# A change to a kernel

A Trainium2 kernel in raw Bass. Each change is traced through the code before it is run; then its result is given, and at the end why.

## The inputs

From the reference program:

~~~python
D_MODEL = 1024
BATCH = 1
SEQ = 256
DEPTH = 2
GRID_W = 64
CTX_LEN = 256
EPS = 1e-6
A_HEADS = 4
A_HEAD_DIM = 128
A_WIDTH = A_HEADS * A_HEAD_DIM
SHORT_CONV_W = 5
DELTA_CHUNK = 64
B_Q_HEADS = 8
B_KV_HEADS = 2
B_HEAD_DIM = 64
B_GROUP = B_Q_HEADS // B_KV_HEADS
B_WIDTH = B_Q_HEADS * B_HEAD_DIM
B_KV_WIDTH = B_KV_HEADS * B_HEAD_DIM
ROPE_AXIS_PAIRS = B_HEAD_DIM // 4
ROPE_THETA = 10000.0
Q_BLOCK = 128
OFF_Z_A = 3 * A_WIDTH
OFF_BA_A = OFF_Z_A + A_WIDTH
OFF_Q_B = OFF_BA_A + 4 * A_HEADS
OFF_K_B = OFF_Q_B + B_WIDTH
OFF_V_B = OFF_K_B + B_KV_WIDTH
HYB_IN_WIDTH = OFF_V_B + B_KV_WIDTH
MIX_WIDTH = A_WIDTH + B_WIDTH
CONF_WIDTH = D_MODEL
CONF_KERNEL = 31
FFN_HIDDEN = ((8 * D_MODEL + 3 * 256 - 1) // (3 * 256)) * 256
N_EVEN = (DEPTH + 1) // 2
N_ODD = DEPTH // 2
F32 = jnp.float32
DEPTH_2 = 1
CHUNK = 64
S5_WIDTH = 512
S5_GROUP = 16
S5_GROUPS = S5_WIDTH // S5_GROUP
S5_STATE = 64
CONV_WIDTH = 512
CONV_K = 3
ATTN_HEADS = 8
HEAD_DIM = 64
N_BRANCH = 3
def setup_inputs(seed=0):
    out = dict(first_inputs(seed))
    for name, value in second_inputs(seed + 1).items():
        if name != "x":
            out[name + "_2"] = value
    return out
def setup_inputs(seed=0):
    import zlib
    import numpy as np
    out = dict(_drawn_inputs(seed))
    spreads = {}
    factors = {'hyb_out_norm': 9.218,
     'hyb_q_norm': 8.0,
     'hyb_k_norm': 8.0,
     'conf_b_in': 6.629,
     'conf_dw_b': 4.382,
     'conf_ln_b': 7.177,
     'conf_b_out': 4.943,
     'b_gate_2': 8.0,
     's5_a_re_2': 64.0,
     's5_a_im_2': 34.496,
     's5_log_dt_2': 37.712,
     's5_b_re_2': 46.912,
     's5_b_im_2': 48.6,
     's5_c_re_2': 48.84,
     's5_c_im_2': 48.08}
    for name, (base, spread) in spreads.items():
        noise = np.random.default_rng([zlib.crc32(name.encode()), seed]).standard_normal(out[name].shape)
        drawn = base * np.exp(spread * noise) if base else spread * noise
        out[name] = __import__('jax').numpy.asarray(drawn.astype(out[name].dtype))
    for name, factor in factors.items():
        out[name] = (out[name] * factor).astype(out[name].dtype)
    return out
~~~

## The kernel

This version passes the check below. Parts that the changes do not touch are left out, as marked.

~~~python
from contextlib import ExitStack
import numpy as np
import concourse.bass as bass
from concourse import mybir
F32 = mybir.dt.float32
BF16 = mybir.dt.bfloat16
ALU = mybir.AluOpType
ACT = mybir.ActivationFunctionType
AXX = mybir.AxisListType.X
P = 128
D = 1024
T = 256
KT = D // P
# ... lines 14 to 20 left out
FFN_H = 2816
NF = FFN_H // P
NF2 = 4 * D // P
HYB_T = 1296
HYB_TC = HYB_T // 4
# ... lines 26 to 28 left out
LEVELS = 7
# ... lines 30 to 32 left out
TWO_PI = float(2 * np.pi)
TWO_PI_PARTS = [6.28125, 0.0019350051879882812, float(2 * np.pi - 6.28125 - 0.0019350051879882812)]
ROUND = 12582912.0
# ... lines 36 to 55 stand in the diff
COLS = [
    ("cond", 16), ("b_mod", 96), ("g_mix_pre", 16), ("g_mix_post", 16), ("g_ffn_pre", 16),
    ("g_ffn_post", 16), ("conf_b_in", 16), ("conf_dw_w", 8 * CONF_K), ("conf_dw_b", 8),
    ("conf_ln_g", 8), ("conf_ln_b", 8), ("hyb_conv", 12 * CONV_A), ("g_pre_mix_2", 8),
# ... lines 60 to 62 left out
ROWS = [("a_log", 8), ("dt_bias", 8), ("b_f", 8), ("out_norm", HD), ("qk_norm", 640)]
CONSTS = [
    ("ident", P), ("ones", P), ("le", P), ("lt", P), ("ge", P), ("gt", P), ("neg_f", P),
    ("neg_b", P), ("levels", 2 * LEVELS * P), ("cos", TT * AHD), ("sin", TT * AHD), ("tvec", 32),
]
def offsets(table):
    at, out = 0, {}
    for name, n in table:
        out[name] = (at, n)
        at += n
    return out, at
COL_AT, NCOLS = offsets(COLS)
ROW_AT, NROWS = offsets(ROWS)
CONST_AT, NCONSTS = offsets(CONSTS)
# ... lines 77 to 103 left out
        self.engine, self.sem, self.n = engine, sem, 0
    def mark(self, ins):
        self.n += 1
        ins.then_inc(self.sem, 1)
# ... lines 108 to 112 left out
class Banks:
    def __init__(self):
        self.n = [0] * 8
    def take(self, bank):
        self.n[bank] += 1
        return bank, self.n[bank] - 1
    def turn(self, n, banks=(0, 1, 2, 3)):
        return [self.take(banks[i % len(banks)]) for i in range(n)]
BANKS = Banks()
USE = {}
def take_y(name):
# ... lines 124 to 130 stand in the diff
NATT = AH * TT
USE["att_s"] = BANKS.turn(NATT, (0, 1, 2))
# ... lines 133 to 136 left out
USE["gates"] = BANKS.take(6)
# ... lines 138 to 146 left out
for _s in range(4):
    for _d in range(2):
        if _s:
            USE["ks", _s, _d] = BANKS.take(_d)
    for _d in range(2):
        USE["vn", _s, _d] = BANKS.take(2 + _d)
        if _s >= 2:
            USE["os", _s, _d] = BANKS.take(4 + _d)
            USE["oi", _s, _d] = BANKS.take(6 + _d)
        if _s < 3:
            USE["ds", _s, _d] = BANKS.take(_d)
USE["y_t"] = BANKS.turn(2, (0, 1))
USE["row", 0] = BANKS.turn(2, (2, 3))
take_y(("y", 0))
USE["norm2"] = BANKS.turn(4)
# ... lines 162 to 167 stand in the diff
USE["row", 2] = BANKS.turn(2, (2, 3))
take_y(("y", 2))
USE["norm4"] = BANKS.turn(4)
USE["row", 3] = BANKS.turn(2, (0, 1))
USE["ffn1"] = BANKS.turn(NF)
# ... lines 173 to 177 left out
USE["cum"] = BANKS.take(6)
# ... lines 179 to 183 left out
for _b in range(4):
    USE["s5_y"].append(BANKS.take(6))
    USE["glu"].append(BANKS.take(7))
# ... lines 187 to 196 left out
DONE = []
CHUNKS_OF = {_name: _chunks for _name, _chunks, _ in STREAM}
# ... lines 199 to 206 stand in the diff
    elif _name == "hyb_t":
        _u = USE[_name][9 if _j == 3 else 2 * _j + 1]
    elif _name == "in_v":
        _u = USE[_name][2 * _j + 1]
    elif _name == "conf_i":
        _u = USE[_name][_j]
    elif _name == "branch":
        _u = USE[_name][4 * _j + 3]
    elif _j == _chunks - 1:
        _u = USE["y", {"hyb_o": 0, "ffn0": 1, "conf_o": 2, "ffn1": 3, "out2": 4, "ff": 5}[_name]][0]
    else:
        _u = None
    if _u is None:
        _used += 1
        DONE.append(("used", _used))
    else:
        DONE.append((_u[0], _u[1] + 1))
# ... lines 224 to 230 stand in the diff
            return ctx.enter_context(nc.sbuf_tensor(name, [P, n], dt))
        def sem(name):
            return ctx.enter_context(nc.semaphore(name))
        def view(t, at, *dims):
            n = int(np.prod(dims))
            v = t[:, at:at + n]
# ... lines 237 to 241 left out
        def bc_in(ap, n):
            return ap.unsqueeze(2).to_broadcast([ap.shape[0], ap.shape[1], n])
        def bc_out(ap, n):
            return ap.unsqueeze(1).to_broadcast([ap.shape[0], n, ap.shape[1]])
        ring = sb("ring", SLOTS * SLOT)
        h = view(sb("h", TT * D), 0, TT, D)
# ... lines 248 to 252 left out
        consts = sb("consts", NCONSTS)
        cols = sb("cols", NCOLS)
        rows = sb("rows", NROWS)
        rowbc = sb("rowbc", D)
        diag = sb("diag", D)
        arena = sb("arena", 16384)
# ... lines 259 to 266 left out
        mod_t = sb("mod", 2 * 96)
        ngain = view(sb("ngain", 7 * KT), 0, 7, KT)
        nshift = view(sb("nshift", 7 * KT), 0, 7, KT)
        pcol = view(sb("pcol", 6 * KT), 0, 6, KT)
        zeros = sb("zeros", 512, BF16)
        brow = tok_t[:, 0:D]
        psum = ctx.enter_context(nc.psum_tensor("psum", [P, 8 * 512], F32))
        def bank(use):
            b = use[0] if isinstance(use, tuple) else use
            return psum[:, 512 * b:512 * b + 512]
        Y = psum[:, 2048:4096].rearrange("p (t n) -> p t n", t=TT)
        def slot(c):
            s = c % SLOTS
            return ring[:, s * SLOT:(s + 1) * SLOT]
        def col(name):
            at, n = COL_AT[name]
            return cols[:, at:at + n]
        def row(name):
            at, n = ROW_AT[name]
            return rows[:, at:at + n]
        def const(name):
# ... lines 288 to 293 stand in the diff
        sin_t = const("sin").rearrange("p (t n) -> p t n", t=TT)
        modT = view(mod_t, 0, 2, 48, 2)
# ... lines 296 to 302 left out
        cv = view(arena, 0, 12, 2, T)
        cin = view(arena, 8192, 12, 2, T + 4)
# ... lines 305 to 307 left out
        qk = view(arena, 8192, TT, 640)
        rot_a = view(arena, 9472, TT, 640)
        rot_b = view(arena, 10752, TT, 640)
# ... lines 311 to 319 left out
        X = view(arena, 0, 8, 512)
        XT = view(arena, 4096, 8, 512)
# ... lines 322 to 350 left out
        cu = view(arena, 0, KT, T + CONF_K - 1)
        cc = view(arena, 2304, KT, T)
        csq = view(arena, 4352, KT, T)
        csig = view(arena, 6400, 2, T)
        crs = arena[:, 6912:6912 + T]
        cout = csq
        ring_ready = [sem(f"ring_ready{s}") for s in range(SLOTS)]
        ring_used = sem("ring_used")
        bank_full = [sem(f"bank_full{b}") for b in range(8)]
        bank_free = [sem(f"bank_free{b}") for b in range(8)]
        x_loaded, ctx_loaded = sem("x_loaded"), sem("ctx_loaded")
# ... lines 362 to 367 stand in the diff
        zeros_ready = sem("zeros_ready")
        margins = sem("margins")
        mod_ready = sem("mod_ready")
        norm_ss, norm_ms, norm_sd, norm_x = (sem(f"norm_{x}") for x in ("ss", "ms", "sd", "x"))
        post_ss, post_ms, post_sd = (sem(f"post_{x}") for x in ("ss", "ms", "sd"))
        h_ready = sem("h_ready")
# ... lines 374 to 436 left out
        def wait_free(pe, use):
            if use[1]:
                pe.wait_ge(bank_free[use[0]], use[1])
        def wait_full(eng, use):
            eng.wait_ge(bank_full[use[0]], use[1] + 1)
        def wait_read(eng, use):
            eng.wait_ge(bank_free[use[0]], use[1] + 1)
        def filled(ins, use):
            ins.then_inc(bank_full[use[0]], 1)
        def freed(ins, use):
            ins.then_inc(bank_free[use[0]], 1)
        @block.sync
        def _(sp):
            def load(c, name, j, i=0):
                width = w[name].shape[2]
                part = w[name][j, :, :] if isinstance(i, int) else \
                    w[name][bass.ds(j + i, 1), :, :].rearrange("a p n -> p (a n)")
                sp.dma_start(slot(c)[:, 0:width], part).then_inc(ring_ready[c % SLOTS], 16)
            def wait_used(c, i=0):
                if c >= SLOTS:
                    who, count = DONE[c - SLOTS]
                    if who in ("used", "sums"):
                        sp.wait_ge(ring_used if who == "used" else sums_ready, count + SLOTS * i)
                    else:
                        sp.wait_ge(bank_full[who], count + i)
# ... lines 462 to 468 stand in the diff
                    wait_used(c0 + j)
                    load(c0 + j, name, j)
                turns = (n - head) // SLOTS
                if turns > 1:
                    with sp.Fori(0, turns) as i:
                        for s in range(SLOTS):
                            wait_used(c0 + head + s, i)
                            load(c0 + head + s, name, head + s, SLOTS * i)
                    head += turns * SLOTS
                for j in range(head, n):
                    wait_used(c0 + j)
                    load(c0 + j, name, j)
            for t in range(TT):
                sp.wait_ge(h_ready, 10 + t + 1)
                sp.dma_start(out[t * P:(t + 1) * P, :], h[:, t, :]).then_inc(stored, 16)
            sp.wait_ge(stored, 16 * TT)
        @block.tensor
        def _(pe):
            mm = nc.tensor.matmul
            def wait_ring(c, i=0):
                pe.wait_ge(ring_ready[c % SLOTS], 16 * (c // SLOTS + 1) + 16 * i)
            def transposes(use, parts):
                wait_free(pe, use)
                for n, part in enumerate(parts):
                    last = nc.tensor.transpose(bank(use)[:, n * P:(n + 1) * P], part, ident)
                filled(last, use)
            def norm(i):
                pe.wait_ge(norm_x, 2 * (i + 1))
                src = ybuf if i == 0 else nrm
                for kp, use in enumerate(USE[f"norm{i}"]):
                    transposes(use, [src[:, t, k * P:(k + 1) * P]
                                     for k in (2 * kp, 2 * kp + 1) for t in range(TT)])
# ... lines 501 to 522 stand in the diff
            def feature_block(use, weights, rhs, out_at=0):
                for k in range(KT):
                    last = mm(bank(use)[:, out_at:out_at + rhs(k).shape[1]],
                              weights[:, k * P:(k + 1) * P], rhs(k), start=(k == 0), stop=(k == KT - 1))
                return last
            def row_bc(p):
                pe.wait_ge(diag_ready, p + 1)
                for half, use in enumerate(USE["row", p]):
                    wait_free(pe, use)
                    filled(mm(bank(use), ones, diag[:, half * 512:half * 512 + 512], start=True, stop=True), use)
# ... lines 533 to 539 left out
            def out_rows(c0, lhs, p, wait=None, bias=False):
                wait_y(p)
                if bias:
                    for t in range(TT):
                        for half in range(2):
                            mm(Y[:, t, half * 512:half * 512 + 512], ones[0:1, :],
                               brow[0:1, half * 512:half * 512 + 512], start=True, stop=False)
                for c in range(4):
                    wait_ring(c0 + c)
                    for kk in range(2):
# ... lines 550 to 552 left out
                        for t in range(TT):
                            for half in range(2):
                                at = kk * D + half * 512
                                last = mm(Y[:, t, half * 512:half * 512 + 512],
                                          lhs[:, k, t * P:(t + 1) * P], slot(c0 + c)[:, at:at + 512],
                                          start=(k == 0 and not bias), stop=(k == KT - 1))
                    if c < 3:
                        last.then_inc(ring_used, 1)
# ... lines 561 to 573 stand in the diff
                    else:
                        pe.wait_ge(bank_free[use[0]], use[1] + i)
                    last = feature_block(use, slot(c)[:, 0:D], lambda k: aT[:, k, 0:T])
# ... lines 577 to 583 stand in the diff
                            last = mm(Y[:, t, half * 512:half * 512 + 512], hT[:, parity, t * P:(t + 1) * P],
                                      slot(c)[:, at_out + half * 512:at_out + half * 512 + 512],
                                      start=False, stop=stop)
                    if stop:
                        filled(last, USE["y", p][0])
# ... lines 589 to 619 stand in the diff
            for c in range(4):
                wait_ring(CHUNK["hyb_f", c])
                for b in range(3):
                    use = USE["hyb_f"][3 * c + b]
                    wait_free(pe, use)
                    width = 2 * T if 3 * c + b < 8 else T
# ... lines 626 to 633 stand in the diff
                for tile in range(TT if c < 3 else 2 * TT):
                    use = next(uses)
                    wait_free(pe, use)
                    wt = slot(CHUNK["hyb_t", c])
                    for k in range(KT):
# ... lines 639 to 655 stand in the diff
                    q0 = 64 * (a % 2)
                    use = USE["att_s"][n]
                    wait_free(pe, use)
                    filled(mm(bank(use), qbT[q0:q0 + 64, a // 2, t * P:(t + 1) * P], kbT[q0:q0 + 64, :],
# ... lines 660 to 685 left out
            pe.wait_ge(mod_ready, 2)
# ... lines 687 to 689 left out
            for n in range(6):
                wait_read(pe, USE["to_tok"][n])
                src = ktok[:, n, :] if n < 4 else qtok[:, n - 4, :]
# ... lines 693 to 745 left out
            for s in range(4):
                for d in range(2):
                    st = ORDER[d][s]
                    if s:
                        wait_read(pe, USE["ds", s - 1, d])
# ... lines 751 to 766 left out
                for d in range(2):
                    st = ORDER[d][s]
                    wait_read(pe, USE["vn", s, d])
                    if s < 3:
                        pe.wait_ge(ktail_ready, 2 * s + d + 1)
                        use = USE["ds", s, d]
                        wait_free(pe, use)
                        filled(per_head(use, hs(kt_st, d), hs(vn_st, d)), use)
                    if s >= 2:
                        use = USE["oi", s, d]
                        wait_free(pe, use)
                        filled(per_head(use, hs(intraT, 2 * d + st), hs(vn_st, d)), use)
# ... lines 779 to 783 left out
                wait_read(pe, use)
            out_rows(FIRST["hyb_o"], yT, 0)
            norm(2)
# ... lines 787 to 792 stand in the diff
            for c in range(8):
                wait_ring(c0 + c)
                use = USE["conf_i"][c]
                wait_free(pe, use)
                feature_block(use, slot(c0 + c)[:, 0:D], lambda k: aT[:, k, 0:T])
                filled(feature_block(use, slot(c0 + c)[:, D:2 * D], lambda k: aT[:, k, 0:T], T), use)
            for n, src in enumerate((cc, csq)):
                use = USE["ln"][n]
                wait_free(pe, use)
                for k in range(KT):
                    pe.wait_ge((conv31, csq_done)[n], k + 1)
                    last = mm(bank(use)[:, 0:T], ones, src[:, k, :], start=(k == 0), stop=(k == KT - 1))
                filled(last, use)
            row_bc(2)
            pe.wait_ge(brow_loaded, 16)
            out_rows(FIRST["conf_o"], cout, 2, lambda k: pe.wait_ge(conf_out, k + 1), True)
# ... lines 809 to 928 left out
            for j in range(8):
# ... lines 930 to 932 left out
                at = (j % 2) * 12 * P
# ... lines 934 to 943 left out
            out_rows(FIRST["out2"], mT, 4, lambda k: pe.wait_ge(merged, k + 1))
# ... lines 945 to 949 left out
        def _(act):
            fn = nc.scalar.activation
            ch = Chain(act, act_c)
            act.dma_start(cols[:, :], cols_in).then_inc(cols_loaded, 16)
            act.dma_start(ybuf_t[:, :].rearrange("p (t n) -> p t n", t=TT), ctx_in.rearrange("(t p) n -> p t n", p=P)).then_inc(ctx_loaded, 16)
            act.dma_start(h, x_in.rearrange("(t p) n -> p t n", p=P)).then_inc(x_loaded, 16)
            act.dma_start(consts[:, :], consts_in).then_inc(consts_loaded, 16)
            act.dma_start(rows[:, :], rows_in).then_inc(rows_loaded, 16)
            act.wait_ge(cols_loaded, 16)
            fn(cond[:, :], col("cond"), ACT.Silu).then_inc(cond_ready, 1)
            def norm_stats(i):
                src = ybuf if i == 0 else h
                for t in range(TT):
# ... lines 963 to 966 left out
                    else:
                        act.wait_ge(h_ready, 2 * (i - 2) + t + 1)
# ... lines 969 to 972 left out
            def norm_evac(i):
                at = T if i == 0 else 0
# ... lines 975 to 994 left out
            def ffn(name, n, func, stage):
                uses = USE[name]
                def one(j, i=0):
                    act.wait_ge(bank_full[uses[j][0]], uses[j][1] + 1 + i)
                    if j >= 2:
                        act.wait_ge(bank_free[uses[j - 2][0]], uses[j - 2][1] + 1 + i)
                    fn(sg[:, j % 2, :], bank(uses[j])[:, 0:T], func).then_inc(act_on, 1)
                for j in range(2):
                    one(j)
                turns = (n - 2) // SLOTS
                with act.Fori(0, turns) as i:
                    for q in range(SLOTS):
                        one(2 + q, i)
                for j in range(2 + SLOTS * turns, n):
                    one(j)
            norm_stats(0)
            norm_stats(1)
            act.wait_ge(mod_ready, 1)
# ... lines 1013 to 1019 left out
            uses = iter(USE["hyb_t"])
            for c in range(4):
                for t in range(TT):
                    use = next(uses)
                    wait_full(act, use)
                    at = c * HYB_TC
# ... lines 1026 to 1039 left out
            act.wait_ge(bank_free[USE["hyb_t"][5][0]], USE["hyb_t"][5][1] + 1)
# ... lines 1041 to 1094 left out
            for n, use in enumerate(USE["to_feat"]):
                wait_full(act, use)
                dst = kT[:, n // 2, :, (n % 2) * P:(n % 2 + 1) * P] if n < 4 else qT[:, :, (n - 4) * P:(n - 3) * P]
# ... lines 1098 to 1121 left out
                wait_full(act, use)
                freed(fn(yT[:, 0:4, t * P:(t + 1) * P], bank(use).rearrange("p (a b) -> p a b", a=NH), ACT.Copy), use)
# ... lines 1124 to 1129 stand in the diff
            act.dma_start(arena[:, 15400:15912], glu_in).then_inc(late_loaded, 16)
            act.dma_start(arena[:, 12328:12840], b_in).then_inc(late_loaded, 16)
            act.dma_start(brow[0:1, :], b_out_in).then_inc(brow_loaded, 16)
# ... lines 1133 to 1138 stand in the diff
                wait_full(act, use)
                if c >= 2:
                    wait_read(act, USE["conf_i"][c - 2])
                fn(csig[:, c % 2, :], bank(use)[:, T:2 * T], ACT.Sigmoid,
                   bias=col("conf_b_in")[:, 8 + c:9 + c]).then_inc(csig_ready, 1)
            for k in range(KT):
# ... lines 1145 to 1148 left out
            for k in range(KT):
# ... lines 1150 to 1171 left out
            for b, use in enumerate(USE["in_a"]):
                wait_full(act, use)
                dst = (uT, q2T, k2T)[b // 4][:, b % 4, :]
# ... lines 1175 to 1232 left out
            for _ in filler:
# ... lines 1234 to 1242 left out
            ffn("ff", NF2, ACT.Relu, 4)
            post_stats(5)
        @block.vector
        def _(dve):
# ... lines 1247 to 1273 stand in the diff
                    for p, name in ((4, "g_post_mix_2"), (5, "g_post_mlp_2")):
# ... lines 1275 to 1293 stand in the diff
                        else:
                            ins = stt(dst, part, value, dst, ALU.mult, ALU.add)
                        if (k, n) == (KT - 1, len(todo) - 1):
                            ins.then_inc(sums_ready, 1)
                        else:
# ... lines 1299 to 1305 stand in the diff
            def norm_scale(i):
                dve.wait_ge(norm_ss, 2 * (i + 1))
                mean_eps(nms[:, 2 * i:2 * i + 2], nss[:, 2 * i:2 * i + 2], D).then_inc(norm_ms, 1)
                dve.wait_ge(norm_sd, i + 1)
                ch(v.reciprocal(nrs[:, 2 * i:2 * i + 2], nsd[:, 2 * i:2 * i + 2]))
                src, dst = (ybuf, ybuf) if i == 0 else (h, nrm)
                if i == 1:
                    dve.wait_ge(x_loaded, 16)
                for t in range(TT):
                    ts(dst[:, t, :], src[:, t, :], nrs[:, 2 * i + t:2 * i + t + 1], None, ALU.mult).then_inc(norm_x, 1)
            def norm_evac(i):
                at = T if i == 0 else 0
# ... lines 1318 to 1325 left out
            def row_diag(p):
                if p:
                    wait_full(dve, USE["row", p - 1][1])
                tt(view(diag, 0, KT, P), bc_out(ident, KT), bc_in(pcol[:, p, :], P), ALU.mult).then_inc(diag_ready, 1)
            def post(p):
                dve.wait_ge(post_ss, 2 * (p + 1))
                mean_eps(pms[:, 2 * p:2 * p + 2], pss[:, 2 * p:2 * p + 2], D).then_inc(post_ms, 1)
# ... lines 1333 to 1337 left out
                for t in range(TT):
                    last = stt(ybuf[:, t, :], Y[:, t, :], prs[:, 2 * p + t:2 * p + t + 1], rowbc[:, :], ALU.mult, ALU.mult)
                    if t == 0:
                        ch(last)
                    else:
# ... lines 1343 to 1349 stand in the diff
                    if j >= 2:
                        dve.wait_ge(ring_used, used + j - 1 + SLOTS * i)
# ... lines 1352 to 1378 stand in the diff
                for b in range(4 * grp, 4 * grp + 4):
                    wait_read(dve, USE["hyb_f"][b])
                    ch.mark(ts(cv[:, b, 0:n, :], cin[:, b, 0:n, 0:T], taps[:, b, 0:1], None, ALU.mult))
                for k in range(1, CONV_A):
                    ch.sync()
                    for b in range(4 * grp, 4 * grp + 4):
                        last = stt(cv[:, b, 0:n, :], cin[:, b, 0:n, k:k + T], taps[:, b, k:k + 1], cv[:, b, 0:n, :], ALU.mult, ALU.add)
# ... lines 1386 to 1395 stand in the diff
            ch.sync()
# ... lines 1397 to 1403 stand in the diff
                ts(att_p[:, n % 3, :], att_p[:, n % 3, :], att_inv[:, n:n + 1], None, ALU.mult).then_inc(att_norm, 1)
            for n in range(NATT):
# ... lines 1406 to 1420 left out
            for n in range(6):
                use = USE["to_tok"][n]
                dst = ktok[:, n, :] if n < 4 else qtok[:, n - 4, :]
# ... lines 1424 to 1462 left out
            for level in range(1, LEVELS):
                dst = X if level < LEVELS - 1 else XT
# ... lines 1465 to 1469 left out
            for s in range(4):
# ... lines 1471 to 1496 left out
                for d in range(2):
                    st = ORDER[d][s]
                    if s >= 2:
                        use = USE["os", s, d]
                        wait_full(dve, use)
                        dst = o_sum[:, st, :] if s == 2 else tmp_st[:, d, :]
# ... lines 1503 to 1519 left out
                tt(ymix[:, t, :], ymix[:, t, :], zgate[:, t, :], ALU.mult).then_inc(y_mixed, 1)
            post(0)
# ... lines 1522 to 1530 stand in the diff
            dww = col("conf_dw_w").rearrange("p (b k) -> p b k", k=CONF_K)
            for grp in range(4):
                pair = (2 * grp, 2 * grp + 1)
                for c in pair:
                    use = USE["conf_i"][c]
# ... lines 1536 to 1538 left out
                for c in pair:
                    wait_read(dve, USE["conf_i"][c])
# ... lines 1541 to 1624 left out
            for g2 in range(2):
                r = slice(64 * g2, 64 * g2 + 64)
                for part, (x, y, op) in enumerate(((w0, w1, ALU.subtract), (w2, w3, ALU.add))):
                    dst = bbd[r, part, :, :].rearrange("p a (q g e) -> p (a q) g e", q=4, g=2)[:, :, g2, :]
# ... lines 1629 to 1760 left out
        def _(pool):
# ... lines 1762 to 1773 left out
            for st in range(4):
                src = ptok[:, st, 768:784] if st < 2 else pctx[:, st - 2, 256:272]
                gp.tensor_copy(ba[:, st, :], src).then_inc(ba_ready, 1)
# ... lines 1777 to 1831 left out
            for s in range(3):
                for d in range(2):
                    st = ORDER[d][s]
# ... lines 1835 to 1841 stand in the diff
            ch.sync()
            gp.memset(tick[:, :], 0.0).then_inc(margins, 1)
            pool.wait_ge(h_ready, 6)
# ... lines 1845 to 1847 left out
            for n in range(4):
                kt, h0 = n // 2, 4 * (n % 2)
                wait_read(pool, USE["cum_k"][n])
                dst = ck1[:, h0:h0 + 4, P:2 * P] if kt else ck0[:, h0:h0 + 4, :]
                tt(dst, dst, bc_out(const("neg_b"), 4), ALU.subtract).then_inc(masked, 1)
            def tables(i):
                grid = lambda x: x.rearrange("p (a b) -> p a b", a=16)
                c_b, c_a = (small_trig[:, 0, i, at:at + 16] for at in (0, 16))
                s_b, s_a = (small_trig[:, 1, i, at:at + 16] for at in (0, 16))
# ... lines 1857 to 1871 left out
def lay_out(inputs):
# ... lines 1873 to 1886 left out
    for layer in range(2):
# ... lines 1888 to 1925 left out
    cols = np.concatenate([packed[n].reshape(P, -1) for n, _ in COLS], 1)
# ... lines 1927 to 1931 left out
    rows = np.broadcast_to(np.concatenate([flat[n] for n, _ in ROWS]), (P, NROWS))
# ... lines 1933 to 1943 left out
    out = {f"w_{k}": x for k, x in w.items()}
    out.update(
        cols=cols, rows=rows, consts=constants(), b_out=a["conf_b_out"].reshape(1, D),
# ... lines 1947 to 1951 left out
def kernel(**inputs):
    import concourse.bacc as bacc
    from concourse.bass_utils import run_bass_kernel_spmd
    arrays = lay_out(inputs)
# ... lines 1956 to 1962 stand in the diff
~~~

## The check

Each version is built for the chip and then run in the instruction-level simulator with its race detector on. The run must end, and the outputs must be finite and agree with the reference within bounds. A version can fail by a data race, a semaphore race, a deadlock, NaN or inf, wrong values, a read of memory that it has not written, or a refusal by the build. The simulator fills memory that was never written with NaN and refuses most reads of bytes that still belong to an earlier tile.

## Change 1, to the kernel above

~~~diff
--- before.py
+++ after.py
@@ -36,20 +36,21 @@
 MOD_C = 384
 NMOD = 6 * D // MOD_C
 MOD_CTX = 6
-MOD0_PE = (0, 2, 4, 9, 13)
+MOD0_PE = (0, 2, 5)
 SUMS = {key: n for n, key in enumerate([(0, j) for j in range(NMOD) if j not in MOD0_PE]
                                        + [(1, j) for j in range(NMOD)])}
 STREAM = [
-    ("mod0", NMOD, 8 * MOD_C), ("hyb_f", 4, 3072), ("hyb_t", 4, 8 * HYB_TC), ("mod1", NMOD, 8 * MOD_C),
+    ("mod0", NMOD, 8 * MOD_C), ("hyb_f", 4, 3072), ("hyb_t", 4, 8 * HYB_TC),
     ("hyb_o", 4, 2048), ("ffn0", NF, 3072), ("conf_i", 8, 2048), ("conf_o", 4, 2048),
     ("ffn1", NF, 3072), ("in_a", 4, 3072), ("in_v", 2, 8 * V2C), ("in_b", 4, 3072),
     ("in_g", 8, 3072), ("branch", 4, 3072), ("out2", 4, 2048), ("ff", NF2, 2048),
 ]
 SLOTS = 4
 SLOT = 3072
-ORDERED = [("mod0", _j) for _j in range(NMOD)]
+ORDERED = [("mod0", _j) for _j in range(MOD_CTX)]
 for _j in range(8):
-    ORDERED += [("hyb_f", _j) if _j < 4 else ("hyb_t", _j - 4), ("mod1", 2 * _j), ("mod1", 2 * _j + 1)]
+    ORDERED += [("hyb_f", _j) if _j < 4 else ("hyb_t", _j - 4), ("mod0", MOD_CTX + _j)]
+ORDERED += [("mod0", _j) for _j in range(MOD_CTX + 8, NMOD)] + [("hyb_o", _j) for _j in range(4)]
 ORDERED += [(_name, _j) for _name, _chunks, _ in STREAM[4:] for _j in range(_chunks)]
 CHUNK = {key: _n for _n, key in enumerate(ORDERED)}
 FIRST = {_name: CHUNK[_name, 0] for _name, _, _ in STREAM}
@@ -124,7 +125,7 @@
     before = BANKS.n[4:7]
     USE[name] = BANKS.take(7), before
 USE["norm0"] = BANKS.turn(4)
-USE["norm1"] = BANKS.turn(4)
+USE["norm1"] = BANKS.turn(4, (4, 5, 6, 0))
 USE["hyb_f"] = BANKS.turn(12)
 USE["hyb_t"] = BANKS.turn(10)
 USE["att_qk"] = BANKS.turn(3)
@@ -162,6 +163,7 @@
 USE["row", 1] = BANKS.turn(2, (0, 1))
 USE["ffn0"] = BANKS.turn(NF)
 take_y(("y", 1))
+USE["mod1"] = BANKS.take(1)
 USE["norm3"] = BANKS.turn(4, (2, 3, 0, 1))
 USE["conf_i"] = BANKS.turn(8)
 USE["ln"] = BANKS.turn(2, (0, 1))
@@ -199,8 +201,8 @@
 _used = 0
 for _name, _j in ORDERED:
     _chunks = CHUNKS_OF[_name]
-    if _name in ("mod0", "mod1") and (int(_name[3]), _j) in SUMS:
-        DONE.append(("sums", SUMS[int(_name[3]), _j] + 1))
+    if _name == "mod0" and (0, _j) in SUMS:
+        DONE.append(("sums", SUMS[0, _j] + 1))
         continue
     if _name in ("hyb_f", "in_a", "in_b", "in_g"):
         _u = USE[_name][3 * _j + 2]
@@ -224,7 +226,7 @@
 def used_before(name):
     return max([n for s, n in DONE[:FIRST[name]] if s == "used"], default=0)
 ORDER = ((2, 3, 0, 1), (3, 2, 1, 0))
-def build(nc, w, cols_in, rows_in, consts_in, b_out_in, c_bd_in, glu_in, b_in, x_in, ctx_in, out):
+def build(nc, w, w_mod1, cols_in, rows_in, consts_in, b_out_in, c_bd_in, glu_in, b_in, x_in, ctx_in, out):
     ctx = ExitStack()
     with ctx:
         def sb(name, n, dt=F32):
@@ -288,6 +290,8 @@
             at, n = CONST_AT[name]
             return consts[:, at:at + n]
         macs, macs_ctx = view(yT_t, 0, 4, MOD_C), view(z_t, 0, 2, MOD_C)
+        macs1 = arena[:, 4 * T:4 * T + 6 * D]
+        mod_buf = arena[:, 4 * T + 6 * D:4 * T + 6 * D + 8 * MOD_C]
         ident, ones = const("ident"), const("ones")
         levels = const("levels").rearrange("p (d l n) -> p d l n", d=2, l=LEVELS)
         cos_t = const("cos").rearrange("p (t n) -> p t n", t=TT)
@@ -362,6 +366,7 @@
         cols_loaded, consts_loaded = sem("cols_loaded"), sem("consts_loaded")
         rows_loaded, late_loaded, brow_loaded = sem("rows_loaded"), sem("late_loaded"), sem("brow_loaded")
         sums_ready = sem("sums_ready")
+        mod1_loaded = sem("mod1_loaded")
         mac = sem("mac")
         mod_mm = sem("mod_mm")
         cond_ready = sem("cond_ready")
@@ -462,7 +467,7 @@
             for c in range(FIRST["hyb_o"]):
                 wait_used(c)
                 load(c, *ORDERED[c])
-            for name, n, _ in STREAM[4:]:
+            for name, n, _ in STREAM[3:]:
                 c0 = FIRST[name]
                 head = min(n, SLOTS)
                 for j in range(head):
@@ -501,22 +506,22 @@
             def wait_aT(i):
                 for use in USE[f"norm{i}"]:
                     wait_read(pe, use)
-            def mod(layer, j):
-                own = layer == 0 and j in MOD0_PE
-                c = CHUNK[f"mod{layer}", j]
+            def mod0(j):
+                own = j in MOD0_PE
+                c = CHUNK["mod0", j]
                 if own:
                     wait_ring(c)
                 else:
-                    n = SUMS[layer, j]
+                    n = SUMS[0, j]
                     pe.wait_ge(sums_ready, n + 1)
                 for b in range(3):
-                    at = 3584 - 512 * layer + 2 * (3 * j + b)
+                    at = 3584 + 2 * (3 * j + b)
                     if own:
                         for k in range(KT):
                             last = mm(psum[:, at:at + 2], slot(c)[:, k * MOD_C + b * P:k * MOD_C + (b + 1) * P],
                                       cond[:, 2 * k:2 * k + 2], start=(k == 0), stop=(k == KT - 1))
                         continue
-                    if layer == 0 and j < MOD_CTX:
+                    if j < MOD_CTX:
                         mm(psum[:, at + 1:at + 2], macs_ctx[:, n % 2, b * P:(b + 1) * P], ones[:, 0:1], start=True, stop=True)
                     last = mm(psum[:, at:at + 1], macs[:, n % 4, b * P:(b + 1) * P], ones[:, 0:1], start=True, stop=True)
                 last.then_inc(ring_used if own else mod_mm, 1)
@@ -561,13 +566,14 @@
                     else:
                         filled(last, USE["y", p][0])
             def ffn(name, n, p, gated):
-                c0, uses, at_out = FIRST[name], USE[name], (2 if gated else 1) * D
+                uses, at_out = USE[name], (2 if gated else 1) * D
                 wait_y(p)
                 pe.wait_ge(zeros_ready, 1)
                 for t in range(TT):
                     for half in range(2):
                         mm(Y[:, t, half * 512:half * 512 + 512], zeros[:, 0:P], zeros[:, :], start=True, stop=False)
-                def block_in(c, use, i=0):
+                def block_in(j, i=0):
+                    c, use = CHUNK[name, j], uses[j]
                     wait_ring(c, i)
                     if isinstance(i, int):
                         wait_free(pe, use)
@@ -577,7 +583,8 @@
                     if gated:
                         last = feature_block(use, slot(c)[:, D:2 * D], lambda k: aT[:, k, 0:T], T)
                     filled(last, use)
-                def block_out(c, use, parity, i=0, stop=False):
+                def block_out(j, i=0, stop=False):
+                    c, use, parity = CHUNK[name, j], uses[j], j % 2
                     pe.wait_ge(bank_free[use[0]], use[1] + 1 + i)
                     for t in range(TT):
                         for half in range(2):
@@ -589,31 +596,24 @@
                     else:
                         last.then_inc(ring_used, 1)
                 for j in range(2):
-                    block_in(c0 + j, uses[j])
+                    block_in(j)
                     if j:
-                        block_out(c0, uses[0], 0)
+                        block_out(0)
                 turns = (n - 2) // SLOTS
                 with pe.Fori(0, turns) as i:
-                    for q in range(SLOTS):
-                        j = 2 + q
-                        block_in(c0 + j, uses[j], i)
-                        block_out(c0 + j - 1, uses[j - 1], (j - 1) % 2, i)
+                    for j in range(2, 2 + SLOTS):
+                        block_in(j, i)
+                        block_out(j - 1, i)
                 for j in range(2 + SLOTS * turns, n):
-                    block_in(c0 + j, uses[j])
-                    block_out(c0 + j - 1, uses[j - 1], (j - 1) % 2)
-                block_out(c0 + n - 1, uses[n - 1], (n - 1) % 2, 0, True)
+                    block_in(j)
+                    block_out(j - 1)
+                block_out(n - 1, 0, True)
+            pe.wait_ge(cond_ready, 1)
+            mod0(0)
             pe.wait_ge(consts_loaded, 16)
-            pe.wait_ge(cond_ready, 1)
-            held = []
-            for j in range(NMOD):
-                if j in MOD0_PE:
-                    mod(0, j)
-                else:
-                    held.append(j)
-                if len(held) > 1:
-                    mod(0, held.pop(0))
-            mod(0, held[0])
             norm(0)
+            for j in range(1, MOD_CTX):
+                mod0(j)
             norm(1)
             wait_aT(0)
             wait_aT(1)
@@ -626,8 +626,7 @@
                     last = feature_block(use, slot(CHUNK["hyb_f", c])[:, b * D:(b + 1) * D], lambda k: aT[:, k, 0:width])
                     filled(last, use)
                 if c:
-                    mod(1, 2 * c - 2)
-                    mod(1, 2 * c - 1)
+                    mod0(MOD_CTX + c - 1)
             uses = iter(USE["hyb_t"])
             for c in range(4):
                 wait_ring(CHUNK["hyb_t", c])
@@ -639,17 +638,15 @@
                         last = mm(bank(use)[:, 0:HYB_TC], aT[:, k, tile * P:(tile + 1) * P],
                                   wt[:, k * HYB_TC:(k + 1) * HYB_TC], start=(k == 0), stop=(k == KT - 1))
                     filled(last, use)
-                mod(1, 2 * c + 6)
-                mod(1, 2 * c + 7)
-            mod(1, 14)
-            mod(1, 15)
+                mod0(MOD_CTX + c + 3)
+            for j in range(MOD_CTX + 7, NMOD):
+                mod0(j)
             pe.wait_ge(att_rope, 1)
             for t in range(TT):
                 transposes(USE["att_qk"][t], [rot_a[:, t, m * P:(m + 1) * P] for m in range(4)])
             transposes(USE["att_qk"][2], [kctx[:, 0, :], kctx[:, 1, :], rot_a[:, 0, 512:640], rot_a[:, 1, 512:640]])
             for use in USE["att_qk"]:
                 wait_read(pe, use)
-            pe.wait_ge(mod_ready, 1)
             for n in range(NATT + 4):
                 if n < NATT:
                     a, t = n // 2, n % 2
@@ -787,6 +784,12 @@
             row_bc(1)
             wait_aT(2)
             ffn("ffn0", NF, 1, True)
+            pe.wait_ge(sums_ready, SUMS[1, NMOD - 1] + 1)
+            use = USE["mod1"]
+            wait_free(pe, use)
+            for b in range(3 * NMOD):
+                last = mm(bank(use)[:, b:b + 1], macs1[:, b * P:(b + 1) * P], ones[:, 0:1], start=True, stop=True)
+            filled(last, use)
             norm(3)
             wait_aT(3)
             c0 = FIRST["conf_i"]
@@ -1124,6 +1127,7 @@
             row_copy(0)
             post_stats(0)
             norm_stats(2)
+            act.wait_ge(mod_ready, 2)
             norm_evac(2)
             row_copy(1)
             act.dma_start(tok_t[:, 1024:2048], c_bd_in).then_inc(late_loaded, 16)
@@ -1133,6 +1137,7 @@
             ffn("ffn0", NF, ACT.Silu, 0)
             post_stats(1)
             norm_stats(3)
+            act.wait_ge(mod_ready, 3)
             norm_evac(3)
             for c in range(8):
                 use = USE["conf_i"][c]
@@ -1247,27 +1252,42 @@
             v = nc.vector
             tt, ts, stt = v.tensor_tensor, v.tensor_scalar, v.scalar_tensor_tensor
             ch = Chain(dve, dve_c)
-            def mod(layer):
-                dve.wait_ge(mod_mm, SUMS[layer, NMOD - 1] + 1)
+            def mod(layer, vectors):
                 if layer == 0:
                     dve.wait_ge(ring_used, len(MOD0_PE))
-                src = psum[:, 3584 - 512 * layer:3584 - 512 * layer + 96].rearrange("p (n c) -> p n c", c=2)
+                    src = psum[:, 3584:3680].rearrange("p (n c) -> p n c", c=2)
+                    dve.wait_ge(mod_mm, SUMS[0, NMOD - 1 if 5 in vectors else MOD_CTX - 2] + 1)
+                else:
+                    use = USE["mod1"]
+                    wait_full(dve, use)
+                    src = bank(use)[:, 0:48].unsqueeze(2)
                 b = col("b_mod")[:, 48 * layer:48 * layer + 48]
                 m = modT[:, layer, :, :]
-                for c in range(2 if layer == 0 else 1):
-                    n = 16 if c else 48
-                    ch.mark(tt(m[:, 0:n, c], src[:, 0:n, c], b[:, 0:n], ALU.add))
+                early, late = 0 in vectors, 5 in vectors
+                n0, n1 = 8 * vectors[0], 8 * vectors[-1] + 8
+                for c in range(2 if layer == 0 and early else 1):
+                    last = tt(m[:, n0:n1, c], src[:, n0:n1, c], b[:, n0:n1], ALU.add)
+                    if layer:
+                        freed(last, use)
+                        wait_read(dve, use)
+                    else:
+                        ch.mark(last)
                 ch.sync()
                 gain = lambda name: col(name)[:, KT * layer:KT * layer + KT]
-                todo = [(1 + 2 * layer, 0, "g_mix_pre", 0), (2 + 2 * layer, 24, "g_ffn_pre", 0)]
-                if layer == 0:
-                    todo.append((0, 0, "g_mix_pre", 1))
+                todo = []
+                if early:
+                    todo.append((1 + 2 * layer, 0, "g_mix_pre", 0))
+                    if layer == 0:
+                        todo.append((0, 0, "g_mix_pre", 1))
+                if late:
+                    todo.append((2 + 2 * layer, 24, "g_ffn_pre", 0))
                 for i, at, name, c in todo:
                     ch.mark(stt(ngain[:, i, :], m[:, at + 8:at + 16, c], 1.0, gain(name), ALU.add, ALU.mult))
                     ch.mark(v.tensor_copy(nshift[:, i, :], m[:, at:at + 8, c]))
-                ch.mark(tt(pcol[:, 2 * layer, :], m[:, 16:24, 0], gain("g_mix_post"), ALU.mult))
-                ch.mark(tt(pcol[:, 2 * layer + 1, :], m[:, 40:48, 0], gain("g_ffn_post"), ALU.mult))
-                if layer == 0:
+                if late:
+                    ch.mark(tt(pcol[:, 2 * layer, :], m[:, 16:24, 0], gain("g_mix_post"), ALU.mult))
+                    ch.mark(tt(pcol[:, 2 * layer + 1, :], m[:, 40:48, 0], gain("g_ffn_post"), ALU.mult))
+                if layer == 0 and late:
                     for i, name in ((5, "g_pre_mix_2"), (6, "g_pre_mlp_2")):
                         ch.mark(v.tensor_copy(ngain[:, i, :], col(name)))
                         ch.mark(v.memset(nshift[:, i, :], 0.0))
@@ -1275,19 +1295,30 @@
                         ch.mark(v.tensor_copy(pcol[:, p, :], col(name)))
                 ch.sync()
                 v.memset(vtick[:, :], 0.0).then_inc(mod_ready, 1)
-            def mod_sums(layer, j):
-                c, n = CHUNK[f"mod{layer}", j], SUMS[layer, j]
-                dve.wait_ge(ring_ready[c % SLOTS], 16 * (c // SLOTS + 1))
-                if n >= 4:
-                    dve.wait_ge(mod_mm, n - 3)
-                todo = [(macs[:, n % 4, :], 0, MOD_C)]
-                if layer == 0 and j < MOD_CTX:
-                    todo.insert(0, (macs_ctx[:, n % 2, :], 1, MOD_C))
-                    if n >= 2:
-                        dve.wait_ge(mod_mm, n - 1)
+            def mod_sums(layer, j, i=0):
+                n = SUMS[layer, j]
+                if layer:
+                    chunk = mod_buf
+                    dve.wait_ge(mod1_loaded, 16 * (j + 1) + 16 * SLOTS * i)
+                else:
+                    c = CHUNK["mod0", j]
+                    chunk = slot(c)
+                    dve.wait_ge(ring_ready[c % SLOTS], 16 * (c // SLOTS + 1))
+                if layer:
+                    dst = macs1[:, j * MOD_C:(j + 1) * MOD_C] if isinstance(i, int) else \
+                        macs1[:, bass.ds(j * MOD_C + i * (SLOTS * MOD_C), MOD_C)]
+                    todo = [(dst, 0, MOD_C)]
+                else:
+                    todo = [(macs[:, n % 4, :], 0, MOD_C)]
+                    if n >= 4:
+                        dve.wait_ge(mod_mm, n - 3)
+                    if j < MOD_CTX:
+                        todo.insert(0, (macs_ctx[:, n % 2, :], 1, MOD_C))
+                        if n >= 2:
+                            dve.wait_ge(mod_mm, n - 1)
                 for k in range(KT):
                     for n, (dst, which, width) in enumerate(todo):
-                        part = slot(c)[:, k * MOD_C:(k + 1) * MOD_C]
+                        part = chunk[:, k * MOD_C:(k + 1) * MOD_C]
                         value = cond[:, 2 * k + which:2 * k + which + 1]
                         if k == 0:
                             ins = ts(dst, part, value, None, ALU.mult)
@@ -1299,7 +1330,7 @@
                             ins.then_inc(mac, 1)
                             mac_n[0] += 1
                     if k < KT - 1:
-                        dve.wait_ge(mac, mac_n[0])
+                        dve.wait_ge(mac, mac_n[0] + SLOTS * (KT - 1) * i)
             mac_n = [0]
             def mean_eps(out, src, n):
                 return ts(out, src, 1.0 / n, EPS, ALU.mult, ALU.add)
@@ -1343,7 +1374,7 @@
                         freed(last, use)
                         wait_read(dve, use)
                     tt(h[:, t, :], h[:, t, :], ybuf[:, t, :], ALU.add).then_inc(h_ready, 1)
-            def ffn(name, n, base, second):
+            def ffn(name, n, base, second, mods=0):
                 uses, used = USE[name], used_before(name)
                 def one(j, i=0):
                     dve.wait_ge(act_on, base + j + 1 + SLOTS * i)
@@ -1352,27 +1383,32 @@
                     freed(tt(hT[:, j % 2, :], sg[:, j % 2, :], bank(uses[j])[:, second:second + T], ALU.mult), uses[j])
                 for j in range(2):
                     one(j)
-                turns = (n - 2) // SLOTS
+                turns = (mods or n - 2) // SLOTS
                 with dve.Fori(0, turns) as i:
                     for q in range(SLOTS):
                         one(2 + q, i)
+                        if mods:
+                            mod_sums(1, q, i)
+                if mods:
+                    mac_n[0] += SLOTS * (KT - 1) * (turns - 1)
                 for j in range(2 + SLOTS * turns, n):
                     one(j)
             v.memset(zeros[:, :], 0.0).then_inc(zeros_ready, 1)
             dve.wait_ge(cols_loaded, 16)
             dve.wait_ge(cond_ready, 1)
-            for j in range(NMOD):
-                if (0, j) in SUMS:
-                    mod_sums(0, j)
-            mod(0)
+            first = [j for j in range(MOD_CTX) if j not in MOD0_PE]
+            mod_sums(0, first[0])
             dve.wait_ge(ctx_loaded, 16)
             norm_scale(0)
             norm_scale(1)
+            for j in first[1:]:
+                mod_sums(0, j)
+            mod(0, (0, 1))
             dve.wait_ge(consts_loaded, 16)
             norm_evac(0)
             norm_evac(1)
-            for j in range(8):
-                mod_sums(1, j)
+            for j in range(MOD_CTX, MOD_CTX + 4):
+                mod_sums(0, j)
             taps = col("hyb_conv").rearrange("p (b k) -> p b k", k=CONV_A)
             for grp in range(3):
                 n = 2 if grp < 2 else 1
@@ -1386,10 +1422,8 @@
                         if k < CONV_A - 1:
                             ch.mark(last)
                 last.then_inc(conv_done, 1)
-                for j in range(8 + 2 * grp, 10 + 2 * grp):
-                    mod_sums(1, j)
-            for j in range(14, NMOD):
-                mod_sums(1, j)
+                for j in range(MOD_CTX + 4 + 2 * grp, MOD_CTX + 6 + 2 * grp):
+                    mod_sums(0, j)
             dve.wait_ge(att_sq_ready, 4)
             ch.mark(v.reduce_sum(att_ss[:, 0:20], att_sq[:, 0:1280].rearrange("p (a b) -> p a b", b=AHD), axis=AXX))
             ch.mark(v.reduce_sum(att_ss[:, 20:24], att_sq[:, 1280:1536].rearrange("p (a b) -> p a b", b=AHD), axis=AXX))
@@ -1397,7 +1431,7 @@
             mean_eps(att_ss, att_ss, AHD).then_inc(att_ms, 1)
             dve.wait_ge(att_sd, 1)
             v.reciprocal(att_r, att_ss).then_inc(att_rs, 1)
-            mod(1)
+            mod(0, (2, 3, 4, 5))
             def att_scale(n):
                 wait_read(dve, USE["att_s"][n])
                 ch(v.reciprocal(att_inv[:, n:n + 1], att_sum[:, n:n + 1]))
@@ -1522,9 +1556,10 @@
             norm_scale(2)
             row_diag(1)
             norm_evac(2)
-            ffn("ffn0", NF, 0, T)
+            ffn("ffn0", NF, 0, T, NMOD)
             post(1)
             norm_scale(3)
+            mod(1, (0, 1, 2, 3, 4, 5))
             norm_evac(3)
             row_diag(2)
             dve.wait_ge(margins, 2)
@@ -1835,7 +1870,12 @@
                     if s:
                         wait_full(pool, USE["ds", s - 1, d])
                     tt(quad(kt_st[:, d, :]), quad(ktok[:, st, :]), bc_in(etail[:, st, 4 * d:4 * d + 4], P), ALU.mult).then_inc(ktail_ready, 1)
+            pool.wait_ge(h_ready, 2)
+            with pool.Fori(0, NMOD) as j:
+                pool.wait_ge(sums_ready, SUMS[1, 0] + j)
+                pool.dma_start(mod_buf, w_mod1[bass.ds(j, 1), :, :].rearrange("a p n -> p (a n)")).then_inc(mod1_loaded, 16)
             pool.wait_ge(h_ready, 4)
+            wait_full(pool, USE["mod1"])
             ch.mark(gp.memset(cu[:, :, 0:15], 0.0))
             ch.mark(gp.memset(cu[:, :, T + 15:T + 30], 0.0))
             ch.mark(gp.memset(bbd.rearrange("p a b c -> p (a b c)"), 0.0))
@@ -1956,7 +1996,7 @@
     nc = bacc.Bacc("TRN2", target_bir_lowering=False, num_devices=1)
     at = {k: nc.dram_tensor(f"in_{k}", x.shape, F32, kind="ExternalInput").ap() for k, x in arrays.items()}
     out = nc.dram_tensor("out_0", (T, D), F32, kind="ExternalOutput").ap()
-    build(nc, {name: at[f"w_{name}"] for name, _, _ in STREAM}, at["cols"], at["rows"], at["consts"],
+    build(nc, {name: at[f"w_{name}"] for name, _, _ in STREAM}, at["w_mod1"], at["cols"], at["rows"], at["consts"],
           at["b_out"], at["c_bd"], at["glu"], at["b_s5"], at["x"], at["ctx"], out)
     r = run_bass_kernel_spmd(nc, [{f"in_{k}": x for k, x in arrays.items()}], core_ids=[0])
     return r.results[0]["out_0"].reshape(1, T, D)
~~~

### Trace

1. The diff, hunk by hunk.
- `MOD0_PE=(0,2,5)`. `mod1` leaves `STREAM`, `ORDERED` is rebuilt, and `norm1` takes banks 4,5,6,0. `USE["mod1"]` is a use of bank 1, and `DONE` drops layer 1.
- `build` gains `w_mod1`. New views are `macs1` (arena 1024:7168) and `mod_buf` (arena 7168:10240). New semaphore: `mod1_loaded`.
- SP walks `STREAM[3:]`.
- PE: `mod` becomes `mod0`, always in bank 7. The `ffn` helpers are re-indexed, the head is reordered, one `mod_ready` wait goes, and 48 `mod1` matmuls follow `ffn0`.
- ACT: waits for `mod_ready` 2 and 3.
- DVE: `mod` is split by vectors, `mod_sums` gets a loop index, and `ffn0` carries 16 sums.
- Pool: a loop of 16 DMAs and a wait on `mod1`. The call of `build` passes `w_mod1`.

2. Ring order. NMOD = 6144/384 = 16. Chunks 0-5 are mod0 0-5, then 6 hyb_f0, 7 mod0 6, 8 hyb_f1, 9 mod0 7, and so on to 20 hyb_t3, 21 mod0 13, 22 and 23 mod0 14 and 15. hyb_o is 24-27 and ffn0 starts at 28. `STREAM[3]` is now hyb_o, so SP's `STREAM[3:]` matches, and `STREAM[4:]` in `ORDERED` starts at ffn0 because hyb_o is added explicitly. No chunk is doubled or lost.

3. Sum numbering. Layer 0 without 0,2,5 gives j=1→0, 3→1, 4→2, 6→3, ..., 15→12; layer 1 is 13..28. DVE issues 1; 3,4; 6-9; then `range(10+2*grp, 12+2*grp)`: 10,11; 12,13; 14,15. That is ascending, so `("sums", n+1)` names the right increment. PE issues mod0 0; 1-5; 6,7,8 after hyb_f 1,2,3; 9-12 after hyb_t 0-3; then `range(13,16)`. All 16 occur once, in stream order.

4. Can the head deadlock? PE's `mod0(0)` uses slot 0 and `cond` only, so it may precede `consts_loaded`. `norm(0)` needs `norm_x` 2; DVE gives it after sum 0 (chunk 1), with ACT statistics that come before ACT's wait for `mod_ready` 1. Sum n=2 (j=4) waits `mod_mm` >= 1, from `mod0(1)`, which follows `norm(0)`. Chunk 4 waits `used` 1 from `mod0(0)`, and chunk 5 waits sums 1. `mod(0,(0,1))` waits `ring_used` 3 and `mod_mm` SUMS[0,4]+1 = 3, both met before `norm(1)`. `norm1`'s fourth use, bank 0, waits for norm0's evacuation by DVE, which follows `mod(0,(0,1))` in DVE's queue. No cycle.

5. Middle of the stream. Chunk 11 waits sums 4 (j=6), chunk 13 sums 5, chunk 15 sums 6, chunk 17 sums 7: all four sums precede the convolution. Chunk 19 waits sums 8, after group 0, which needs hyb_f blocks 0-3 only. `macs` reuse: n=7 waits `mod_mm` 4, from `mod0(6)`; n=12 waits 9, from `mod0(11)` after hyb_t2, whose chunk 18 is already ahead. Chunks 25-27 wait sums 11, 12, 13. These close.

6. Are the early columns complete? Vectors 0 and 1 read m 0:16. Column 15 is 3*5+0, so j=0..5 suffice. Context columns come from own j=0,2,5 (N=2) and `macs_ctx` for 1,3,4. The late call fills 16:48; its gain uses 32:40, shift 24:32, pcol 16:24 and 40:48. Between them every value is covered.

7. Does DVE read bank 7 while PE writes it? The Trainium skill's PSUM page makes any two engines in one bank and quadrant a collision, even at other columns. After the early read the next PE write there is `mod0(6)`. It lies behind `wait_aT(1)`, whose frees follow `mod_ready` 1, which follows `ch.sync()`. The late read waits `mod_mm` 13, the last bank-7 matmul of `mod0`.

8. The removed `pe.wait_ge(mod_ready, 1)` stood before attention. Could attention write bank 7 before the late DVE read? `att_qk` and `att_s` lie in banks 0-2. The other attention uses are left out. DVE calls `mod(0,(2,3,4,5))`, ending in `ch.sync()`, before the first `att_scale`, so anything PE makes from normalised probabilities follows the read through `att_norm`. Bank 7 work after attention stands behind `pe.wait_ge(mod_ready, 2)`. No printed access escapes.

9. Banks 4-6 for `norm1`. All counts are built by `BANKS`, and `take_y` copies them afterwards. `gates` on bank 6 has a previous use and waits for its free. Layer 1's old columns in bank 6 are gone.

10. The Pool loop. Load j waits `sums_ready >= 13 + j`: j=0 after layer 0's 13 sums, j=1 at 14 (sum (1,0) done), j=15 at 28. The increment rides on the last DVE reader of `mod_buf`, so one buffer is never overwritten early. DVE waits `16*(j+1)+64*i`: 16 first, 144 for trip 2 q=0 (sum 8), 256 last. The DMA page warns that two DMAs in flight on one semaphore fill each other's count; here only one is ever in flight.

11. DVE loop. `turns = 16//4 = 4` covers blocks 2-17 with sums 0-15, and blocks 18-21 follow statically. `one` waits on `act_on` and `ring_used` depend only on j+4i; `used_before("ffn0")` is 3+3 = 6, matching PE's increments. Destination is `j*384 + i*1536`, ending at 6144. `mac` gains 7 per sum, 28 per trip, and the wait adds `SLOTS*(KT-1)*i` = 28i; afterwards 84 is added. This matters because the Vector page says the drain does not make a same-engine read-after-write safe; the wait holds each accumulate.

12. PE `ffn` rewrite: `CHUNK[name,j]` equals c0+j and `j % 2` gives the former parity; `block_out(n-1, 0, True)` passes `stop`. Identical. `mod1`: waits `sums_ready` 29 = 13+16, waits bank 1 free, and writes 48 columns, where b*128 = j*384 + bb*128. Operands are in SBUF and the output is one bank.

13. DVE `mod(1)`: `wait_full`, one add of 48 columns, `freed`, `wait_read`. PE's `norm(3)` takes bank 1 last and waits for that free; `norm_x` comes from `norm_scale(3)` before it. No cycle. `mod_ready` reaches 3 for ACT's evacuation.

14. Arena lifetime. `macs1` and `mod_buf` overlap cu, cc, csq and csig. Pool memsets of `cu` now wait `h_ready` 4 and `wait_full(mod1)`, so PE has read `macs1`. DVE writes of cu follow `mod(1)`, and ACT's `csig` follows conf_i fills behind the mod1 matmuls. At the start, the first DMA waits `h_ready` 2, after post(0), when the delta-rule data have been consumed. The places of `sg` and `hT` and the statistics' scratch are left out; the 4*T offset leaves 1024 columns, exactly two pairs of 256.

15. `w_mod1` is keyed in `arrays` from `w.items()`, whose filling is left out; the previous version needed the same key. The register forms (`ds` in a DMA source, an int plus a loop value in a wait) resemble those of SP's loop. A `ds` in a DVE operand is new, static in length and inside the view.

16. No fault was found. The riskiest access is the late DVE read of bank 7, closed by `mod_mm` 13 before it and `att_norm` after it; next is the single `mod_buf`, closed by `sums_ready >= 13 + j`. Residual doubt is the left-out arena views and attention banks. The forecast is a pass.

Verdict before the run: it passes the check (chance of passing: 77 in 100).

### Result

The version passed the check.

## Why change 1 passed

A near version deadlocked:

~~~text
DeadlockException: Deadlock detected!
simulate(): machine quiescent with 52 timeline(s) still parked — deadlock:
  core 0 I-4228: parked on SemWait { wait: SyncWait { sync_type: semaphore, id: 134, ant_name: Some("mod_ready"), wait_mode: sem_ge_imm, wait_value: Some(1), wait_reg: None }, receive_overhead_ns: 4 }
  core 0 I-468: parked on SemWait { wait: SyncWait { sync_type: semaphore, id: 113, ant_name: Some("bank_free0"), wait_mode: sem_ge_imm, wait_value: Some(1), wait_reg: None }, receive_overhead_ns: 29 }
[cut]
~~~

From that version to this one (the hunks that bear on the fault; 15 others are left out):

~~~diff
--- before.py
+++ after.py
@@ -619,11 +609,11 @@
                     block_out(j - 1)
                 block_out(n - 1, 0, True)
-            pe.wait_ge(consts_loaded, 16)
             pe.wait_ge(cond_ready, 1)
             mod0(0)
+            pe.wait_ge(consts_loaded, 16)
             norm(0)
-            norm(1)
             for j in range(1, MOD_CTX):
                 mod0(j)
+            norm(1)
             wait_aT(0)
             wait_aT(1)
~~~

The weak place was PE's head. `USE["norm1"] = BANKS.turn(4, (4, 5, 6, 0))` makes norm 1's fourth transpose group the second use of bank 0, so it waits for `bank_free0` >= 1, norm 0's evacuation. For bank 0 that is DVE's `norm_evac(0)`, which follows `mod(0, (0, 1))` in DVE's queue. DVE's `mod(0, (0, 1))` raises `mod_ready` only after `ring_used` 3 and `mod_mm` 3, both supplied by `mod0(0)` to `mod0(5)`.

This version runs `norm(0)`, then `for j in range(1, MOD_CTX): mod0(j)`, then `norm(1)`, so those counts arrive before PE can block on bank 0. The near version issued `norm(1)` before that loop. The message matches: I-468 is parked on `bank_free0` >= 1 (by the code, PE in norm 1) and I-4228 on `mod_ready` >= 1 (likely ACT). Only two of 52 parked timelines are shown, but the `bank_free0` wait and the DVE wait in the code close a cycle; the `mod_ready` wait only hangs on it. The rule comes from the code: a queue's waits block everything issued behind them. In the kernel before the change, all layer 0 `mod` calls preceded both norms. The other 15 hunks between the versions are not printed, and the stop can be explained without them; the near version with only the order repaired was not run.

On a chip. No chip run of this version is shown, and a pass in the simulator leaves that open.

The trace in hindsight. The forecast was right. Step 4 decided it: it found that norm 1's bank 0 use depends on `mod(0,(0,1))` and that both counts are "met before `norm(1)`". Step 14 is false in "`macs1` and `mod_buf` overlap cu, cc, csq and csig": `mod_buf` is 7168:10240 and overlaps none of them, while `macs1`, 1024:7168, overlaps all four and also crs, 6912:7168. Step 16 ranked bank 7 and `mod_buf` as riskiest, above the order the near version broke. Steps 8 and 14 rest on left-out attention and arena lines, and step 15 on the unseen filling of `arrays`. The pass settles these for the simulator: the removed attention wait, the arena lifetimes, the `w_mod1` key and the `ds` operand.

To carry over. When a projection's matmuls are split around bank-reusing transposes, trace the reused bank's free back to its producer and confirm that every matmul it needs stands earlier in the same PE queue.
